# A change to a kernel

A Trainium2 kernel in raw Bass. Each change is traced through the code before it is run; then its result is given, and at the end why.

## The inputs

From the reference program:

~~~python
D_MODEL = 1024
BATCH = 1
SEQ = 512
DEPTH = 1
ROPE_THETA = 10000.0
EPS = 1e-6
Q_BLOCK = 128
MLA_HEADS = 4
MLA_Q_RANK = 256
MLA_KV_RANK = 256
MLA_NOPE_DIM = 128
MLA_ROPE_DIM = 64
MLA_V_DIM = 128
DIFF_HEADS = 4
DIFF_QK_DIM = 64
DIFF_V_DIM = 2 * DIFF_QK_DIM
MIX_WIDTH = MLA_HEADS * MLA_V_DIM + DIFF_HEADS * DIFF_V_DIM
IN_SPLITS = (MLA_Q_RANK, MLA_KV_RANK, MLA_ROPE_DIM,
             DIFF_HEADS * 2 * DIFF_QK_DIM, DIFF_HEADS * 2 * DIFF_QK_DIM, DIFF_HEADS * DIFF_V_DIM)
IN_COLS = sum(IN_SPLITS)
N_GROUPS = 4
EXPERTS_PER_GROUP = 8
N_EXPERTS = N_GROUPS * EXPERTS_PER_GROUP
TOP_K = 2
D_EXPERT = 512
MOE_BLOCK = 128
MEM_LEN = 256
HEAD_DIM = 64
N_HEADS = D_MODEL // HEAD_DIM
N_KV_GROUPS = 4
HEADS_PER_GROUP = N_HEADS // N_KV_GROUPS
CMP_BLOCK = 32
CMP_STRIDE = 16
SEL_BLOCK = 64
SEL_TOP_N = 16
WINDOW = 512
SEL_Q_CHUNK = 16
CONV_CH = D_MODEL
CONV_WIDTH = 31
X_HEADS = 4
X_HEAD_DIM = D_MODEL // X_HEADS
D_FF = int(math.ceil(8 * D_MODEL / 3 / 256)) * 256
def setup_inputs(seed=0):
    out = dict(first_inputs(seed))
    for name, value in second_inputs(seed + 1).items():
        if name != "x":
            out[name + "_2"] = value
    return out
def setup_inputs(seed=0):
    import zlib
    import numpy as np
    out = dict(_drawn_inputs(seed))
    spreads = {}
    factors = {'norm1_g': 8.0,
     'q_a_norm_g': 8.0,
     'kv_a_norm_g': 8.0,
     'lambda_q1': 8.0,
     'lambda_q2': 3.873,
     'subln_g': 8.0,
     'norm2_g': 3.931,
     'b_router_group': 6.704,
     'b_router_expert': 7.667,
     'norm_mix_g_2': 6.523,
     'conv_dw_b_2': 12.44,
     'conv_ln_g_2': 23.568,
     'conv_ln_b_2': 22.421,
     'cmp_pos_2': 3.44,
     'norm_x_g_2': 182.685,
     'norm_ffn_g_2': 11.589,
     'final_norm_g_2': 22.832}
    for name, (base, spread) in spreads.items():
        noise = np.random.default_rng([zlib.crc32(name.encode()), seed]).standard_normal(out[name].shape)
        drawn = base * np.exp(spread * noise) if base else spread * noise
        out[name] = __import__('jax').numpy.asarray(drawn.astype(out[name].dtype))
    for name, factor in factors.items():
        out[name] = (out[name] * factor).astype(out[name].dtype)
    return out
~~~

## The kernel

This version passes the check below. Parts that the changes do not touch are left out, as marked.

~~~python
from contextlib import ExitStack
import concourse.bass as bass
from concourse import mybir
F32 = mybir.dt.float32
F32R = mybir.dt.float32r
I32 = mybir.dt.int32
ALU = mybir.AluOpType
ACT = mybir.ActivationFunctionType
AX = mybir.AxisListType.X
P = 128
S = 512
TT = S // P
D = 1024
KT = D // P
EPS = 1e-6
C = 512
SLOT = KT * C
N_DENSE_SLOTS = 4
N_SLOTS = 6
# ... lines 20 to 23 left out
N_EXP = 32
D_EXP = 512
CAP = 64
N_PAIR = N_EXP // 2
N_OVER = 15
N_BLOCKS = N_PAIR + N_OVER
WEIGHTED_BANKS = [0, 1, 3, 6, 7, 2, 4, 5]
# ... lines 31 to 40 left out
K2_COS, K2_SIN, K2_LT, K2_IOTA, K2_TOK, K2_ANTI, K2_N = 0, 128, 384, 512, 640, 644, 772
# ... lines 42 to 49 left out
FIRST = {}
# ... lines 51 to 53 left out
    FIRST[stage] = len(GROUPS)
# ... lines 55 to 107 left out
def emptied(engine, g):
    return sum(e == engine for e in GROUPS[:g + 1])
# ... lines 110 to 153 left out
MORE_SEMS = (["h_ready", "ada_half", "mod_biased", "tile_high", "tile_low", "cmp_read", "extras_loaded", "gates_high", "gates_low", "half_used", "tiles_emptied0", "tiles_emptied1", "tiles_emptied2", "tiles_emptied3", "w_high", "w_low", "x_high",   "x_kept_low",
                "sq_used", "onehot_loaded", "bias_rows_ready", "bias_stored", "pads_set", "conv_ready", "centred", "squared",
              "ln_var_ready", "ln_std_ready", "ln_scaled", "conv_act_ready", "cmp_bias_loaded", "cmp_scores_full",
# ... lines 157 to 167 stand in the diff
    ctx = ExitStack()
    with ctx:
        def sb(name, shape, dt=F32):
            return ctx.enter_context(nc.sbuf_tensor(name, shape, dt))
        def sem(name):
            return ctx.enter_context(nc.semaphore(name))
        def dram(name, shape, dt=F32):
            return nc.dram_tensor(name, shape, dt, kind="Internal").ap()
# ... lines 176 to 180 left out
        slots = sb("slots", [P, N_SLOTS * SLOT])
        area = sb("area", [P, 22016])
        X = sb("X", [P, TT, D])
        late = sb("late", [P, 1024])
        k1 = sb("k1", [P, K1_N])
        cols = sb("cols", [P, V_N])
        ones = sb("ones", [P, P])
# ... lines 188 to 194 stand in the diff
        def slot(i):
            return slots[:, i * SLOT:(i + 1) * SLOT]
        def A(off, n, *dims):
            v = area[:, off:off + n]
            return v.rearrange("p (a b) -> p a b", a=dims[0]) if dims else v
        def E(off, n, *dims):
            v = slots[:, 4 * SLOT + off:4 * SLOT + off + n]
            return v.rearrange("p (a b) -> p a b", a=dims[0]) if dims else v
        def AR(off, n, *dims):
            piece, at = (area0_r, 0) if off < 4096 else (area1_r, 4096) if off < 8432 else (area2_r, 8432)
            v = piece[:, off - at:off - at + n]
            return v.rearrange("p (a b) -> p a b", a=dims[0]) if dims else v
# ... lines 207 to 214 left out
        ID = k1[:, K1_ID:K1_ID + P]
# ... lines 216 to 219 left out
        IOTA = late[:, K2_IOTA:K2_TOK]
# ... lines 221 to 226 left out
        gate1, shift2, scale2, gate2 = (A(4096 + i * D, D) for i in range(4))
# ... lines 228 to 240 left out
        ada_acc = E(2048, 2048, 4)
# ... lines 242 to 266 left out
        FGB = A(19968, D)
        WR = A(18944, 512, KT)
        LO = A(4096, 1024, 8)
        HI = A(19456, 8 * N_BLOCKS, 8)
        XG = A(0, 2048, 2)
        XT = [A(2048, 1024, KT), A(3072, 1024, KT)]
        SG = A(4096, 1024, 2)
# ... lines 274 to 283 stand in the diff
        BROW = A(15400, NG)
        XN4 = A(8432, 4096, TT)
# ... lines 286 to 334 left out
        GT = A(8432, FT * C, FT)
        SA = A(19696, 2048, 4)
# ... lines 337 to 343 stand in the diff
                 "ssq_ready", "var_ready", "std_ready", "xn_ready", "xpose_full", "bank6_emptied", "bank7_emptied",
                 "latent_var", "latent_std", "latents_ready", "rope_ready",
# ... lines 346 to 354 left out
        emptied_sem = {"act": s["act_emptied"], "dve": s["dve_emptied"]}
        block = ctx.enter_context(nc.Block())
        def at_least(engine, semaphore, value):
            if not isinstance(value, int) or value > 0:
                engine.wait_ge(semaphore, value)
        def RS(off, n):
            return A(16384 + off, n)
        def RM(t):
            return RS(672 + 32 * t, 32)
        def R3(off, *dims):
            return bass.AP(area, 16384 + off, [[22016, P]] + [list(d) for d in dims])
# ... lines 366 to 380 left out
        def _(sp):
            def chunk(c, loads):
                prev = before(c)
                if 0 <= prev < 4:
                    sp.wait_ge(s["ada_acc"], prev + 1)
                elif prev >= len(CHUNK_LAST):
                    sp.wait_ge(s["ff_used"], 2 * (prev - len(CHUNK_LAST) + 1))
# ... lines 388 to 399 left out
            sp.dma_start(X[:], io["x"][0].rearrange("(t p) d -> p t d", p=P)).then_inc(s["x_loaded"], 16)
# ... lines 401 to 406 left out
            sp.dma_start(late[:, 0:K2_N], io["k2"]).then_inc(s["consts"], 16)
# ... lines 408 to 417 left out
            chunk(CHUNK_NO["dv"], [(0, w_in[:, :, 1600:2112])])
            ada(4)
# ... lines 420 to 429 stand in the diff
            sp.dma_start(FGB, io["final_norm_g"].partition_broadcast(P)).then_inc(s["router_loaded"], 16)
            sp.dma_start(WR, io["w_router"]).then_inc(s["router_loaded"], 16)
# ... lines 432 to 434 left out
            def expert_weight(i, w, e, loaded):
                k, n = w.shape[2], w.shape[3]
                sp.dma_start((slot(i) if isinstance(i, int) else i).rearrange("p (a k n) -> p a k n", a=1, k=k),
                             w[:, bass.ds(e, 1), :, :]).then_inc(loaded, 16)
# ... lines 439 to 447 left out
            for t in range(TT):
                sp.wait_ge(s["h2_ready"], t + 1)
                sp.dma_start(h2_dram[t * P:(t + 1) * P, :], H2[:, t, :]).then_inc(s["h2_stored"], 16)
            sp.wait_ge(s["xpose_full"], XP["norm2"] + KT)
            sp.wait_ge(s["h2_stored"], 64)
            for side in range(2):
                expert_weight(GATE1[side], wg, 1 + N_PAIR * side, s["second_gate_loaded"])
            def gate_weights(p):
                sp.wait_ge(s["gate_full"], 1 if isinstance(p, int) else p)
                expert_weight(0, wg, p, s["gate_loaded"])
                expert_weight(1, wg, p + N_PAIR, s["gate_loaded"])
            def up_and_down_weights(p):
# ... lines 460 to 462 left out
                sp.wait_ge(s["down_full"], 2 * p)
# ... lines 464 to 471 left out
            sp.wait_ge(s["down_full"], 2 * N_PAIR)
            sp.wait_ge(s["ctl_ready"], 1)
            n_over = sp.value_load(ctl[0:1, N_OVER:N_OVER + 1], min_val=0, max_val=N_OVER)
            with sp.If(n_over > 0):
                with sp.Fori(0, N_OVER) as j:
                    sp.wait_ge(s["down_full"], 2 * N_PAIR + 2 * j)
# ... lines 478 to 481 left out
                sp.wait_ge(s["down_full"], 2 * N_PAIR + 2 * N_OVER)
# ... lines 483 to 554 left out
        def _(pe):
# ... lines 556 to 566 left out
            def accumulate(out, pairs):
                for n, (lhsT, rhs) in enumerate(pairs):
                    last = nc.tensor.matmul(out, lhsT, rhs, start=(n == 0), stop=(n == len(pairs) - 1))
                return last
# ... lines 571 to 619 left out
            def transposes(n, pieces):
                if n >= 2:
                    pe.wait_ge(xpose_emptied[n % 2], n // 2)
                for c0, src in pieces:
                    rows = src.shape[1]
# ... lines 625 to 775 left out
            def sub_sums(h):
                pe.wait_ge(s["sub_squares"], h + 1)
                accumulate(banks[4 + h][:, :], [(ones[:, :], SUBS[:, h, :])]).then_inc(s["sub_full"], 1)
# ... lines 779 to 789 left out
            pe.wait_ge(s["router_loaded"], 48)
# ... lines 791 to 804 left out
            pe.wait_ge(s["dve_emptied"], emptied("dve", FIRST["router_raw"]))
# ... lines 806 to 809 left out
            pe.wait_ge(s["onehot_ready"], 1)
# ... lines 811 to 814 left out
            accumulate(bank[0:32, 128:129], [(RM(u), ones[:, 0:1]) for u in range(TT)]).then_inc(s["proj_done"], 1)
            pe.wait_ge(s["onehot_ready"], 2)
            bank = bank_of(FIRST["over"])
            over = RS(1056, 1)[0:32, :].to_broadcast([32, P])
            accumulate(bank[:, 0:32], [(over, LT[0:32, 0:32])])
            accumulate(bank[:, 32:64], [(over, ID[0:32, 0:32])]).then_inc(s["proj_done"], 1)
            pe.wait_ge(s["onehot_ready"], 3)
            accumulate(bank_of(FIRST["slots"])[:, 0:N_BLOCKS], [(LO[:, n, :], HI[:, n, :]) for n in range(8)]
# ... lines 823 to 831 stand in the diff
                pe.wait_ge(s[f"xg_loaded{b}"], 16 * (it + 1))
                at_least(pe, s["xt_ready"], 2 * p)
                rows = XG[:, b, :].rearrange("q (p k) -> q k p", k=KT)
                for half in range(2):
# ... lines 836 to 841 stand in the diff
                for which, loaded_sem, full_sem in ((0, "gate_loaded", "gate_full"), (1, "up_loaded", "up_full")):
                    second_gate = isinstance(p, int) and p == 1 and which == 0
                    if second_gate:
                        pe.wait_ge(s["second_gate_loaded"], 32)
                    else:
                        pe.wait_ge(s[loaded_sem], 32 * p + 32 if which or isinstance(p, int) and p == 0 else 32 * p)
                    w = [(GATE1[side] if second_gate else slot(2 * which + side)).rearrange("p (k n) -> p k n", k=KT)
                         for side in range(2)]
                    for k in range(KT):
                        for side in range(2):
# ... lines 852 to 861 stand in the diff
                last.then_inc(s["at_full"], 1)
            def moe_down(p, b):
                pe.wait_ge(s["at_ready"], p + 1)
                pe.wait_ge(s["down_loaded"], 32 * p + 32)
                w = [slot(4 + side).rearrange("p (k n) -> p k n", k=4) for side in range(2)]
                for half in range(2):
                    at_least(pe, s["y_ready"], 2 * p - 1 + half)
                    for k in range(4):
                        for side in range(2):
                            piece = slice(CAP * side, CAP * side + CAP)
                            last = nc.tensor.matmul(banks[4 + half][piece, :], AT[b][:, k, piece],
                                                    w[side][:, k, half * C:(half + 1) * C], start=k == 0, stop=k == 3)
                    last.then_inc(s["down_full"], 1)
            def moe_step(it, r):
                p = 2 * it + r
                moe_up(p, r)
                moe_transpose_x(p + 1, it + r, 1 - r)
                moe_transpose_a(p, r)
                moe_down(p, r)
# ... lines 881 to 891 left out
            def weighted_rows(n, selection, y):
                half, t = n // TT, n % TT
                return nc.tensor.matmul(banks[WEIGHTED_BANKS[n]][:, :], selection[:, t * P:(t + 1) * P],
                                        y[:, half * C:(half + 1) * C], start=True, stop=True)
            pe.wait_ge(s["ctl_ready"], 1)
            n_over = pe.value_load(ctl[0:1, N_OVER:N_OVER + 1], min_val=0, max_val=N_OVER)
            with pe.If(n_over > 0):
                pe.wait_ge(s["y_ready"], 2 * N_PAIR)
                with pe.Fori(0, N_OVER) as j:
# ... lines 901 to 918 left out
                    for k in range(4):
                        last = nc.tensor.transpose(banks[7][:, k * P:(k + 1) * P], a_rows[:, k, :], ID)
                    last.then_inc(s["ov_bank_full"], 1)
                    pe.wait_ge(s["ov_at_ready"], j + 1)
                    w = slot(2).rearrange("p (k n) -> p k n", k=4)
                    for half in range(2):
                        accumulate(banks[4 + half][:, :],
                                   [(AT[0][:, k, :], w[:, k, half * C:(half + 1) * C]) for k in range(4)]
# ... lines 927 to 938 stand in the diff
                split_feature_major(f"glu_a{n}", hTS)
            for n in range(2):
# ... lines 941 to 955 left out
            pe.wait_ge(s["act_emptied"], emptied("act", FIRST["gh"] + 3))
# ... lines 957 to 984 left out
            pe.wait_ge(s["act_emptied"], emptied("act", FIRST["cmp1"] + 3))
# ... lines 986 to 997 left out
            pe.wait_ge(s["act_emptied"], emptied("act", FIRST["cmp2"] + 1))
# ... lines 999 to 1009 left out
            def nsa_scores(u):
# ... lines 1011 to 1014 left out
                for a in range(2):
                    rows = slice(64 * a, 64 * a + 64)
# ... lines 1017 to 1147 left out
        def _(act):
            steps = [0]
            def then(ins):
                steps[0] += 1
                ins.then_inc(s["act_step"], 1)
                act.wait_ge(s["act_step"], steps[0])
# ... lines 1154 to 1219 left out
            act.wait_ge(s["act_emptied"], emptied("act", FIRST["toep"] + 2))
            act.dma_start(g_dram, BROW[0:NH, :]).then_inc(s["bias_stored"], 16)
            act.wait_ge(s["norm1_ready"], 1)
            for t in range(TT):
                nc.scalar.activation(XN1[:, t, :], X[:, t, :], ACT.Copy, scale=rstd[:, t:t + 1]).then_inc(s["xn_ready"], 1)
# ... lines 1225 to 1227 left out
            for t in range(TT):
                bank = full(FIRST["c"] + t)
                nc.scalar.activation(Z[:, t, :], bank[:, :], ACT.Copy)
                for half in range(2):
                    piece = slice(256 * half, 256 * half + 256)
# ... lines 1233 to 1287 left out
            def split_head(h):
                if h < 4:
                    act.wait_ge(s["pv_emptied"], h + 1)
# ... lines 1291 to 1297 stand in the diff
                    act.wait_ge(s["max_ready"], n + 1)
                    if 4 <= n < 20:
# ... lines 1300 to 1320 left out
            norm_columns("norm2", h2T, A2, B2)
            act.wait_ge(s["router_exp_in"], 1)
# ... lines 1323 to 1329 stand in the diff
                    if half == 0:
                        at_least(act, s["up_full"], p - 1)
                    nc.scalar.activation(XT[b][:, 4 * half:4 * half + 4, :],
                                         banks[6 + half][:, :].rearrange("p (k n) -> p k n", k=4), ACT.Copy
                                         ).then_inc(s["xt_ready"], 1)
            def moe_silu(p, b):
# ... lines 1336 to 1349 stand in the diff
            with act.Fori(1, N_PAIR // 2 - 1) as it:
                moe_step(it, 0)
# ... lines 1352 to 1357 stand in the diff
                with act.Fori(0, N_OVER) as j:
                    for half in range(2):
# ... lines 1360 to 1415 left out
            act.wait_ge(s["act_emptied"], emptied("act", FIRST["pos"] + 1))
# ... lines 1417 to 1563 left out
        def _(dve):
            steps = [0]
            def then(ins):
                steps[0] += 1
                ins.then_inc(s["dve_step"], 1)
                dve.wait_ge(s["dve_step"], steps[0])
# ... lines 1570 to 1646 left out
                nc.vector.tensor_tensor(r4, swapped, sin, ALU.mult).then_inc(s["dve_emptied"], 1)
# ... lines 1648 to 1684 left out
            for t in range(TT):
                for half in range(2):
                    piece = slice(256 * half, 256 * half + 256)
# ... lines 1688 to 1744 left out
            def residual(stage, gate):
                for n in range(8):
                    g = FIRST[stage] + n
                    half, t = n // 4, n % 4
                    piece = slice(half * C, half * C + C)
# ... lines 1750 to 1771 left out
            nc.vector.tensor_scalar(RS(416, C), full(FIRST["router_raw"])[:, :], col(V_BR, 0), None, ALU.add
                                    ).then_inc(s["dve_emptied"], 1)
# ... lines 1774 to 1780 left out
            DM, XE, DEN, RD = 1280, 1284, 1288, 1292
            EID, RANK, OSA, OV, BLK, HI8, LO8, D8, T8 = range(1296, 1368, 8)
# ... lines 1783 to 1802 left out
            by_expert(672, 32).then_inc(s["onehot_ready"], 1)
            nc.vector.tensor_tensor(R3(144, [4, 4], [1, 4]), G3, per_token(GM, 4), ALU.subtract
                                    ).then_inc(s["dve_emptied"], 1)
            dve.wait_ge(s["dve_emptied"], emptied("dve", FIRST["router"]))
            nc.vector.memset(RS(1372, 1), 0.0).then_inc(s["router_exp_in"], 1)
            nc.vector.tensor_tensor(RS(DM, 4), RS(M2, 4), RS(M1, 4), ALU.subtract).then_inc(s["router_exp_in"], 1)
# ... lines 1809 to 1818 left out
            nc.vector.tensor_reduce(RS(1056, 1)[0:32, :], RS(1060, 4)[0:32, :], AX, ALU.add).then_inc(s["onehot_ready"], 1)
# ... lines 1820 to 1822 left out
            nc.vector.tensor_reduce(RS(RANK, 8), R3(800, [32, 8], [1, 32]), AX, ALU.add).then_inc(s["dve_emptied"], 1)
            dve.wait_ge(s["dve_emptied"], emptied("dve", FIRST["rank"]))
# ... lines 1825 to 1840 left out
            then(nc.vector.tensor_tensor(RS(HI8, 8), RS(T8, 8), RS(PAIR, 8), ALU.add))
            then(nc.vector.tensor_tensor(HI, bass.AP(late, K2_IOTA, [[1024, P], [0, 8], [1, N_BLOCKS]]),
                                         R3(HI8, [1, 8], [0, N_BLOCKS]), ALU.is_equal))
            nc.vector.tensor_tensor(HI.rearrange("p (a t) n -> p a t n", a=2), HI.rearrange("p (a t) n -> p a t n", a=2),
                                    bass.AP(late, K2_TOK, [[1024, P], [0, 2], [1, 4], [0, N_BLOCKS]]), ALU.mult
                                    ).then_inc(s["onehot_ready"], 1)
# ... lines 1847 to 1853 stand in the diff
            dve.wait_ge(s["router_exp_out"], 2)
# ... lines 1855 to 1868 stand in the diff
            J1, J2 = R3(1400, [32, N_OVER], [1, 32]), R3(1400 + 32 * N_OVER, [32, N_OVER], [1, 32])
            j7 = bass.AP(late, K2_IOTA, [[1024, P], [1, N_OVER], [0, 32]])
            then(nc.vector.tensor_tensor(RS(1216, 32), RS(1184, 32), RS(1216, 32), ALU.add))
            then(nc.vector.tensor_tensor(J1, R3(1184, [0, N_OVER], [1, 32]), j7, ALU.is_le))
            then(nc.vector.tensor_tensor(J2, R3(1216, [0, N_OVER], [1, 32]), j7, ALU.is_gt))
            then(nc.vector.tensor_tensor(J1, J1, J2, ALU.mult))
            then(nc.vector.tensor_tensor(J1, J1, bass.AP(late, K2_IOTA, [[1024, P], [0, N_OVER], [1, 32]]), ALU.mult))
# ... lines 1876 to 1884 stand in the diff
                at_least(dve, s["down_full"], 2 * p - 2)
                nc.vector.tensor_copy(AT[b], banks[2][:, :].rearrange("p (k n) -> p k n", k=4)
                                      ).then_inc(s["at_ready"], 1)
            def moe_multiply(p, b):
                dve.wait_ge(s["silu_ready"], p + 1)
                dve.wait_ge(s["up_full"], p + 1)
# ... lines 1891 to 1938 stand in the diff
                    eq8 = OV_EQ.rearrange("p (a n) -> p a n", a=8)
                    nc.vector.tensor_tensor(eq8, bass.AP(late, K2_IOTA, [[1024, P], [0, 8], [1, P]]),
                                            bass.AP(small, 244, [[320, P], [1, 8], [0, P]]), ALU.is_equal
                                            ).then_inc(s["ov_vector_step"], 1)
                    dve.wait_ge(s["ov_vector_step"], 13 * j + 2)
                    nc.vector.tensor_tensor(eq8, eq8, bass.AP(wts, 0, [[2 * TT, P], [1, 8], [0, P]]), ALU.mult
# ... lines 1945 to 1950 left out
                    dve.wait_ge(s["ov_bank_full"], 9 * j + 1)
                    nc.vector.tensor_copy(OV_WSEL, banks[3][:, :])
                    nc.vector.tensor_copy(AT[0], banks[7][:, :].rearrange("p (k n) -> p k n", k=4)
                                          ).then_inc(s["ov_at_ready"], 1)
# ... lines 1955 to 1961 stand in the diff
                        add_weighted(n).then_inc(s["ov_vector_step"], 1)
                dve.wait_ge(s["ov_vector_step"], 13 * N_OVER)
            for n in range(2 * TT):
                dve.wait_ge(s["weighted_full"], n + 1)
                ins = add_weighted(n)
# ... lines 1967 to 1982 left out
            def gate_glu(c):
                dve.wait_ge(s["act_emptied"], emptied("act", FIRST[f"glu_g{c // 4}"] + c % 4))
                nc.vector.tensor_tensor(V[:, c, PAD:VW_], full(FIRST[f"glu_a{c // 4}"] + c % 4)[:, :], V[:, c, PAD:VW_],
                                        ALU.mult).then_inc(s["dve_emptied"], 1)
# ... lines 1987 to 1989 left out
            for c in range(0, KT, 2):
                if c == 0 or c == 4:
                    dve.wait_ge(s["dve_emptied"], emptied("dve", FIRST[f"glu_a{c // 4}"] + 3))
# ... lines 1993 to 2017 left out
            nc.vector.memset(small[:, 154:155], 0.0).then_inc(s["dve_emptied"], 1)
            nc.vector.tensor_scalar(RSQ, full(FIRST["ln_var"])[:, :], EPS, None, ALU.add).then_inc(s["dve_emptied"], 1)
            dve.wait_ge(s["dve_emptied"], emptied("dve", FIRST["ln_var"]))
            nc.vector.memset(small[:, 154:155], 0.0).then_inc(s["ln_var_ready"], 1)
# ... lines 2022 to 2037 left out
            for i in range(TT):
                then(nc.vector.tensor_reduce(cm[i], p3[i], AX, ALU.max))
                nc.vector.tensor_tensor(p3[i], p3[i], by_head(i), ALU.subtract).then_inc(s["cmp_shifted"], 1)
# ... lines 2041 to 2051 left out
                nc.vector.tensor_tensor(GC[:, c, :], full(g)[:, :], GC[:, c, :], ALU.mult).then_inc(s["dve_emptied"], 1)
# ... lines 2053 to 2072 left out
            dve.wait_ge(s["dve_emptied"], emptied("dve", FIRST["pw"] + 7))
# ... lines 2074 to 2110 left out
            def x_low_outputs(h):
                for c in (2 * h, 2 * h + 1):
                    dve.wait_ge(s["x_kept"], c + 1)
# ... lines 2114 to 2128 left out
            for j in range(FT // 2):
                for n in range(2):
                    g = FIRST["ffin"] + 4 * j + 2 + n
                    dve.wait_ge(s["act_emptied"], emptied("act", g - 2))
                    nc.vector.tensor_tensor(GT[:, 2 * j + n, :], full(g)[:, :], SA[:, (2 * j + n) % 4, :], ALU.mult
                                            ).then_inc(s["dve_emptied"], 1)
            for t in range(TT):
                for half in range(2):
                    dve.wait_ge(s["ff_full"], 2 * t + half + 1)
                    piece = slice(half * C, half * C + C)
                    ins = nc.vector.tensor_tensor(X[:, t, piece], banks[2 * t + half][:, :], X[:, t, piece], ALU.add)
                ins.then_inc(s["x_ff"], 1)
            dve.wait_ge(s["fg2_loaded"], 16)
            final_norm(FG2)
        @block.gpsimd
        def _(pool):
            nc.gpsimd.memset(RB[32:33, :], 8 * NEG).then_inc(s["pads_set"], 1)
            pool.wait_ge(s["consts"], 48)
            for j in range(4, 12):
# ... lines 2148 to 2155 stand in the diff
                    m = lows[0]
                    pool.wait_ge(s["w_high"], m + 1)
                    nc.gpsimd.tensor_tensor(low_half(m), raw_half(m), high_half(m), ALU.subtract
                                            ).then_inc(s["w_low"], 1)
                    lows[0] += 1
            def low_tile(number, low, whole, high):
                pool.wait_ge(s["tile_high"], number)
                nc.gpsimd.tensor_tensor(low, whole, high, ALU.subtract).then_inc(s["tile_low"], 1)
# ... lines 2164 to 2181 left out
            pool.wait_ge(s["router_loaded"], 48)
            pool.wait_ge(s["proj_done"], FIRST["modcols2"] + 1)
            nc.gpsimd.tensor_scalar(scale2, scale2, 1.0, 1.0, ALU.mult, ALU.add).then_inc(s["pool_step"], 1)
            pool.wait_ge(s["pool_step"], 1)
            nc.gpsimd.tensor_tensor(scale2, scale2, G2B, ALU.mult).then_inc(s["pool_step"], 1)
            pool.wait_ge(s["pool_step"], 2)
            pool.wait_ge(s["xn_ready"], 2 * TT)
            for t in range(TT):
                nc.gpsimd.tensor_tensor(H2[:, t, :], XN2[:, t, :], scale2, ALU.mult).then_inc(s["pool_step"], 1)
                pool.wait_ge(s["pool_step"], 3 + t)
# ... lines 2192 to 2212 stand in the diff
                pool.wait_ge(s["xt_full"], 2 * N_PAIR)
                for j in range(N_OVER):
                    if j:
                        pool.wait_ge(s["ov_xt_full"], 2 * j)
                    nc.gpsimd.indirect_dma_start(out=XG[:, 0, :], out_offset=None, in_=h2_dram[:, :],
                                                 in_offset=bass.IndirectOffsetOnAxis(
                                                     ap=idx[:, N_PAIR + j:N_PAIR + j + 1], axis=0)
# ... lines 2220 to 2226 left out
            nc.gpsimd.tensor_tensor(WGS[1], WG, WGS[0], ALU.subtract).then_inc(s["gates_low"], 1)
# ... lines 2228 to 2324 left out
~~~

## The check

Each version is built for the chip and then run in the instruction-level simulator with its race detector on. The run must end, and the outputs must be finite and agree with the reference within bounds. A version can fail by a data race, a semaphore race, a deadlock, NaN or inf, wrong values, a read of memory that it has not written, or a refusal by the build. The simulator fills memory that was never written with NaN and refuses most reads of bytes that still belong to an earlier tile.

## Change 1, to the kernel above

~~~diff
--- before.py
+++ after.py
@@ -157,11 +157,11 @@
               "cmp_shifted", "cmp_exp", "cmp_probs", "cmp_t_full", "cmp_t_ready", "bias_loaded0", "bias_loaded1",
               "nsa_full", "nsa_scored", "nsa_exp", "nsa_rcp", "nsa_probs", "nsa_t_full", "nsa_t_ready0", "nsa_t_ready1",
               "nsa_out", "nsa_kept", "mem_loaded", "x_full", "x_scored", "x_exp", "x_rcp", "x_probs", "x_t_full",
-              "x_t_ready", "x_out", "x_kept", "ff_used", "ff_full", "x_ff", "fg2_loaded", "router_loaded", "zeros_set", "zeros_stored", "h2_ready", "h2_stored", "pool_step", "router_exp_in", "router_exp_out", "onehot_ready",
+              "x_t_ready", "x_out", "x_kept", "ff_used", "ff_full", "x_ff", "fg2_loaded", "router_loaded", "h2_ready", "h2_stored", "pool_step", "router_exp_in", "router_exp_out", "onehot_ready",
               "ctl_ready", "gate_full", "up_full", "down_full", "xt_full", "xt_ready", "silu_ready",
               "a_ready", "at_full", "at_ready", "y_ready", "weighted_full", "x_moe", "x_final"]
-             + ["gate_loaded", "second_gate_loaded", "up_loaded", "down_loaded"] + [f"{n}{b}" for n in ("xg_loaded", "y_stored") for b in range(2)]
-             + [f"yg_loaded{n}" for n in range(4)]
+             + ["gate_loaded", "second_gate_loaded", "up_loaded", "down_loaded"] + [f"{n}{b}" for n in ("xg_loaded",) for b in range(2)]
+             + ["selected", "y_high", "y_low", "rows_full", "rows_added"]
              + ["ov_" + n for n in ("loaded", "gathered", "xt_full", "xt_ready", "up_full", "silu_ready", "a_ready",
                                     "bank_full", "at_ready", "vector_step")])
 def build(nc, io):
@@ -188,7 +188,8 @@
         ones_d = sb("ones_d", [P, P])
         ctl = sb("ctl", [P, N_OVER + 1], I32)
         idx = sb("idx", [P, N_BLOCKS], I32)
-        dest = sb("dest", [P, 2 * TT], I32)
+        slot_token = sb("slot_token", [P, N_BLOCKS])
+        slot_weight = sb("slot_weight", [P, N_BLOCKS])
         wts = sb("wts", [P, 2, TT])
         small = sb("small", [P, 320])
         banks = [ctx.enter_context(nc.psum_tensor(f"bank{i}", [P, C], F32)) for i in range(8)]
@@ -274,10 +275,11 @@
         AA = A(5120, 1024, 2)
         AT = [A(6144, 512, 4), A(6656, 512, 4)]
         GATE1 = [A(8192, SLOT), A(8192 + SLOT, SLOT)]
-        Y = A(16384, 2048, 2)
-        YG = [A(8192 + i * D, D) for i in range(8)]
-        EQ, SELECT, WSEL = A(18432, 1024), A(19456, C), A(18432, C)
-        OV_EQ, OV_SEL, OV_WSEL = A(8192, 1024), A(9216, C), A(9728, C)
+        Y, Y_LOW, Y_HIGH = A(17408 - D, D), AR(17408 - D, D), AR(17408, D)
+        HI_WEIGHT = A(19704, 8 * N_BLOCKS, 8)
+        IOTA4 = A(18944, C)
+        SELECT = [AR(7168, C), AR(7168 + C, C)]
+        OV_EQ, OV_SEL, OV_WSEL, OV_Y = A(8192, 1024), A(9216, C), A(9728, C), A(10240, D)
         last_dest = small[:, 244:252]
         OH = A(14336, NG)
         RB = A(16450, NH)
@@ -337,7 +339,6 @@
         FG2 = A(4096, D)
         g_dram = dram("bias_falling", [NH, NG])
         h2_dram = dram("h2_rows", [S, D])
-        ys_dram = dram("expert_rows", [N_BLOCKS * P, D])
         names = ["w_loaded0", "w_loaded1", "w_loaded2", "w_loaded3", "cols_loaded", "x_loaded", "consts",
                  "proj_done", "act_emptied", "dve_emptied", "ones_set", "ada_acc", "norm1_ready",
                  "act_step", "dve_step", "csil_ready",
@@ -420,10 +421,6 @@
             chunk(CHUNK_NO["up"], [(0, w3(io["w_q_up"][0])), (2 * 768, w3(io["w_kv_up"][0]))])
             for n in range(2):
                 chunk(CHUNK_NO["wo"] + n, [(0, w_out[:, :, n * C:(n + 1) * C])])
-            sp.wait_ge(s["zeros_set"], 1)
-            sp.dma_start(ys_dram[(N_PAIR - 1) * P:, :].rearrange("(b p) d -> p b d", p=P),
-                         bass.AP(slots, 3 * SLOT, [[N_SLOTS * SLOT, P], [0, N_OVER + 1], [1, D]])
-                         ).then_inc(s["zeros_stored"], 16)
             sp.wait_ge(s["pv_emptied"], 8)
             sp.wait_ge(s["sub_ready"], 4)
             sp.dma_start(G2B, io["norm2_g"][0].partition_broadcast(P)).then_inc(s["router_loaded"], 16)
@@ -823,9 +820,8 @@
                        ).then_inc(s["proj_done"], 1)
             pe.wait_ge(s["onehot_ready"], 4)
             bank = bank_of(FIRST["select"])
-            for t in range(TT):
-                last = nc.tensor.transpose(bank[:, t * P:(t + 1) * P], SELECT[:, t * P:(t + 1) * P], ID)
-            last.then_inc(s["proj_done"], 1)
+            accumulate(bank[:, 0:N_BLOCKS], [(LO[:, n, :], HI_WEIGHT[:, n, :]) for n in range(8)]
+                       ).then_inc(s["proj_done"], 1)
             all_emptied(FIRST["select"] + 1)
             transposed_emptied(XP["norm2"] + KT)
             def moe_transpose_x(p, it, b):
@@ -836,6 +832,21 @@
                     for k in range(4):
                         last = nc.tensor.transpose(banks[6 + half][:, k * P:(k + 1) * P], rows[:, 4 * half + k, :], ID)
                     last.then_inc(s["xt_full"], 1)
+            ROW_BANKS = [3, 2]
+            def expert_rows(out, n, b):
+                half, t = n // TT, n % TT
+                piece = slice(half * C, (half + 1) * C)
+                chosen = SELECT[b][:, t * P:(t + 1) * P]
+                nc.tensor.matmul(out, chosen, Y_HIGH[:, piece], start=True, stop=False)
+                return nc.tensor.matmul(out, chosen, Y_LOW[:, piece], start=False, stop=True)
+            def rows_before(p, n, b):
+                half, t = n // TT, n % TT
+                if n == 0:
+                    pe.wait_ge(s["selected"], p)
+                if t == 0:
+                    pe.wait_ge(s["y_low"], 2 * p - 1 + half)
+                at_least(pe, s["rows_added"], 8 * p - 9 + n)
+                expert_rows(banks[ROW_BANKS[n % 2]][:, :], n, 1 - b).then_inc(s["rows_full"], 1)
             def moe_up(p, b):
                 pe.wait_ge(s["xt_ready"], 2 * p + 2)
                 at_least(pe, s["a_ready"], p)
@@ -852,10 +863,14 @@
                             piece = slice(CAP * side, CAP * side + CAP)
                             last = nc.tensor.matmul(banks[which][piece, :], XT[b][:, k, piece], w[side][:, k, :],
                                                     start=k == 0, stop=k == KT - 1)
-                    last.then_inc(s[full_sem], 1)
+                        if k == KT - 1:
+                            last.then_inc(s[full_sem], 1)
+                        if k % 2 and not (isinstance(p, int) and p == 0):
+                            rows_before(p, TT * which + k // 2, b)
             def moe_transpose_a(p, b):
                 pe.wait_ge(s["a_ready"], p + 1)
                 at_least(pe, s["at_ready"], p)
+                at_least(pe, s["rows_added"], 8 * p)
                 rows = AA[:, b, :].rearrange("q (p k) -> q k p", k=4)
                 for k in range(4):
                     last = nc.tensor.transpose(banks[2][:, k * P:(k + 1) * P], rows[:, k, :], ID)
@@ -927,12 +942,13 @@
                                    ).then_inc(s["down_full"], 1)
                     pe.wait_ge(s["ov_vector_step"], 13 * j + 5)
                     for n in range(2 * TT):
-                        weighted_rows(n, OV_WSEL, Y[:, 0, :]).then_inc(s["ov_bank_full"], 1)
+                        weighted_rows(n, OV_WSEL, OV_Y).then_inc(s["ov_bank_full"], 1)
                 pe.wait_ge(s["ov_vector_step"], 13 * N_OVER)
+            pe.wait_ge(s["selected"], N_PAIR)
             for n in range(2 * TT):
                 if n % TT == 0:
-                    pe.wait_ge(s["y_ready"], 2 * N_PAIR - 1 + n // TT)
-                weighted_rows(n, WSEL, Y[:, 1, :]).then_inc(s["weighted_full"], 1)
+                    pe.wait_ge(s["y_low"], 2 * N_PAIR - 1 + n // TT)
+                expert_rows(banks[WEIGHTED_BANKS[n]][:, :], n, 1).then_inc(s["weighted_full"], 1)
             split_norm_transposes("mix", XN4)
             for n in range(2):
                 split_feature_major(f"glu_g{n}", hTS, later_columns=None if n else "mix")
@@ -1291,7 +1307,7 @@
                 else:
                     act.wait_ge(s["sub_ready"], h - 3)
                 if h == 0:
-                    act.wait_ge(s["zeros_stored"], 16)
+                    act.wait_ge(s["ada_acc"], 12)
                 nc.scalar.activation(WOS[0][:, h, :], mixT[:, h, :], ACT.Copy).then_inc(s["tile_high"], 1)
             for t in range(32):
                 for n in range(first_score(t), first_score(t + 1)):
@@ -1323,7 +1339,6 @@
             nc.scalar.activation(RS(144, 16), RS(144, 16), ACT.Exp).then_inc(s["router_exp_out"], 1)
             act.wait_ge(s["router_exp_in"], 2)
             nc.scalar.activation(RS(1284, 4), RS(1280, 4), ACT.Exp).then_inc(s["router_exp_out"], 1)
-            rows = ys_dram.rearrange("(b p) d -> p b d", p=P)
             def moe_keep_x(p, b):
                 for half in range(2):
                     act.wait_ge(s["xt_full"], 2 * p + 1 + half)
@@ -1336,14 +1351,17 @@
                 act.wait_ge(s["gate_full"], p + 1)
                 at_least(act, s["a_ready"], p - 1)
                 nc.scalar.activation(SG[:, b, :], banks[0][:, :], ACT.Silu).then_inc(s["silu_ready"], 1)
-            def moe_store(p, b):
-                act.wait_ge(s["y_ready"], 2 * p + 2)
-                act.dma_start(rows[:, bass.ds(p, 1), :], Y[:, b:b + 1, :]).then_inc(s[f"y_stored{b}"], 16)
+            def moe_high_y(p):
+                at_least(act, s["rows_full"], 8 * p)
+                for half in range(2):
+                    act.wait_ge(s["y_ready"], 2 * p + 1 + half)
+                    piece = slice(half * C, (half + 1) * C)
+                    nc.scalar.activation(Y_HIGH[:, piece], Y[:, piece], ACT.Copy).then_inc(s["y_high"], 1)
             def moe_step(it, r):
                 p = 2 * it + r
                 moe_silu(p, r)
                 moe_keep_x(p + 1, 1 - r)
-                moe_store(p, r)
+                moe_high_y(p)
             moe_keep_x(0, 0)
             moe_step(0, 0)
             moe_step(0, 1)
@@ -1352,6 +1370,7 @@
                 moe_step(it, 1)
             moe_step(N_PAIR // 2 - 1, 0)
             moe_silu(N_PAIR - 1, 1)
+            moe_high_y(N_PAIR - 1)
             act.wait_ge(s["ctl_ready"], 1)
             n_over = act.value_load(ctl[0:1, N_OVER:N_OVER + 1], min_val=0, max_val=N_OVER)
             with act.If(n_over > 0):
@@ -1847,7 +1866,6 @@
             nc.vector.tensor_copy(RS(1184, 64), over[:, 0:64]).then_inc(s["dve_emptied"], 1)
             then(nc.vector.scalar_tensor_tensor(RS(D8, 8), RS(HI8, 8), float(P), RS(LO8, 8), ALU.mult, ALU.add))
             nc.vector.tensor_scalar(last_dest, RS(D8, 8), -float(P * (N_PAIR - 1)), None, ALU.add)
-            nc.vector.tensor_copy(dest[:, :], RS(D8, 8))
             dve.wait_ge(s["router_exp_out"], 1)
             then(nc.vector.tensor_reduce(RS(GSUM, 4), R3(144, [4, 4], [1, 4]), AX, ALU.add))
             then(nc.vector.reciprocal(RS(GP, 4), RS(GSUM, 4)))
@@ -1855,14 +1873,11 @@
             then(nc.vector.tensor_scalar(RS(DEN, 4), RS(XE, 4), 1.0, None, ALU.add))
             then(nc.vector.reciprocal(RS(RD, 4), RS(DEN, 4)))
             then(nc.vector.tensor_tensor(wts[:, 0, :], RS(GP, 4), RS(RD, 4), ALU.mult))
-            nc.vector.tensor_tensor(wts[:, 1, :], wts[:, 0, :], RS(XE, 4), ALU.mult)
-            def selection(dest, eq, sel):
-                then(nc.vector.tensor_tensor(eq.rearrange("p (a n) -> p a n", a=8),
-                                             bass.AP(late, K2_IOTA, [[1024, P], [0, 8], [1, P]]),
-                                             bass.AP(small, 244, [[320, P], [1, 8], [0, P]]), ALU.is_equal))
-                then(nc.vector.tensor_tensor(eq.rearrange("p (a n) -> p a n", a=8), eq.rearrange("p (a n) -> p a n", a=8),
-                                             bass.AP(wts, 0, [[2 * TT, P], [1, 8], [0, P]]), ALU.mult))
-                return nc.vector.tensor_tensor(sel, eq[:, 0:C], eq[:, C:2 * C], ALU.add)
+            then(nc.vector.tensor_tensor(wts[:, 1, :], wts[:, 0, :], RS(XE, 4), ALU.mult))
+            then(nc.vector.tensor_tensor(HI_WEIGHT, bass.AP(late, K2_IOTA, [[1024, P], [0, 8], [1, N_BLOCKS]]),
+                                         R3(HI8, [1, 8], [0, N_BLOCKS]), ALU.is_equal))
+            nc.vector.tensor_tensor(HI_WEIGHT, HI_WEIGHT, bass.AP(wts, 0, [[2 * TT, P], [1, 8], [0, N_BLOCKS]]), ALU.mult
+                                    ).then_inc(s["onehot_ready"], 1)
             dve.wait_ge(s["dve_emptied"], emptied("dve", FIRST["over"]))
             bank = full(FIRST["slots"])
             nc.vector.tensor_copy(idx[:, :], bank[:, 0:N_BLOCKS]).then_inc(s["dve_emptied"], 1)
@@ -1876,9 +1891,12 @@
             then(nc.vector.tensor_reduce(RS(OVER_OF, N_OVER), J1, AX, ALU.add))
             nc.vector.tensor_copy(ctl[:, 0:N_OVER], RS(OVER_OF, N_OVER))
             then(nc.vector.tensor_copy(ctl[:, N_OVER:N_OVER + 1], RS(1216 + 31, 1)))
-            selection(last_dest, EQ, SELECT).then_inc(s["onehot_ready"], 1)
+            for t in range(TT):
+                nc.vector.tensor_scalar(IOTA4[:, t * P:(t + 1) * P], IOTA, float(t * P), None, ALU.add)
             bank = full(FIRST["select"])
-            nc.vector.tensor_copy(WSEL, bank[:, :]).then_inc(s["dve_emptied"], 1)
+            nc.vector.tensor_copy(slot_weight[:, :], bank[:, 0:N_BLOCKS]).then_inc(s["dve_emptied"], 1)
+            dve.wait_ge(s["dve_emptied"], emptied("dve", FIRST["slots"]))
+            then(nc.vector.tensor_copy(slot_token[:, :], idx[:, :]))
             nc.vector.memset(small[:, 154:155], 0.0).then_inc(s["ctl_ready"], 1)
             def moe_keep_a(p, b):
                 dve.wait_ge(s["at_full"], p + 1)
@@ -1891,48 +1909,34 @@
                 at_least(dve, s["at_full"], p - 1)
                 nc.vector.tensor_tensor(AA[:, b, :], banks[1][:, :], SG[:, b, :], ALU.mult
                                         ).then_inc(s["a_ready"], 1)
-            def moe_keep_y(p, it, b):
-                at_least(dve, s[f"y_stored{b}"], 16 * it)
+            def moe_select(p, b):
+                nc.vector.tensor_scalar(SELECT[b], IOTA4, slot_token[:, p:p + 1], None, ALU.is_equal
+                                        ).then_inc(s["selected"], 1)
+            def moe_keep_y(p):
                 for half in range(2):
                     dve.wait_ge(s["down_full"], 2 * p + 1 + half)
                     piece = slice(half * C, (half + 1) * C)
-                    nc.vector.tensor_tensor(Y[:, b, piece], banks[4 + half][:, :], gate2[:, piece], ALU.mult
-                                            ).then_inc(s["y_ready"], 1)
-            def moe_step(it, r):
-                p = 2 * it + r
-                moe_multiply(p, r)
-                moe_keep_a(p, r)
-                moe_keep_y(p, it, r)
-            moe_step(0, 0)
-            moe_step(0, 1)
-            with dve.Fori(1, N_PAIR // 2 - 1) as it:
-                moe_step(it, 0)
-                moe_step(it, 1)
-            def expert_rows(t):
-                dve.wait_ge(s[f"yg_loaded{t}"], 32)
-                for a in range(2):
-                    then(nc.vector.scalar_tensor_tensor(X[:, t, :], YG[2 * t + a], wts[:, a, t:t + 1], X[:, t, :],
-                                                        ALU.mult, ALU.add))
-            def add_weighted(n):
+                    nc.vector.scalar_tensor_tensor(Y[:, piece], banks[4 + half][:, :], slot_weight[:, p:p + 1],
+                                                   gate2[:, piece], ALU.mult, ALU.mult).then_inc(s["y_ready"], 1)
+            def add_rows(n, bank):
                 half, t = n // TT, n % TT
                 piece = slice(half * C, (half + 1) * C)
-                return nc.vector.tensor_tensor(X[:, t, piece], X[:, t, piece], banks[WEIGHTED_BANKS[n]][:, :], ALU.add)
-            moe_step(N_PAIR // 2 - 1, 0)
-            p, it = N_PAIR - 1, N_PAIR // 2 - 1
-            moe_multiply(p, 1)
-            moe_keep_a(p, 1)
-            expert_rows(0)
-            expert_rows(1)
-            dve.wait_ge(s["y_stored1"], 16 * it)
-            for half in range(2):
-                dve.wait_ge(s["down_full"], 2 * p + 1 + half)
-                piece = slice(half * C, (half + 1) * C)
-                nc.vector.tensor_tensor(Y[:, 1, piece], banks[4 + half][:, :], gate2[:, piece], ALU.mult
-                                        ).then_inc(s["y_ready"], 1)
-                expert_rows(2 + half)
+                return nc.vector.tensor_tensor(X[:, t, piece], X[:, t, piece], bank[:, :], ALU.add)
+            def add_weighted(n):
+                return add_rows(n, banks[WEIGHTED_BANKS[n]])
+            for p in range(N_PAIR):
+                if p:
+                    at_least(dve, s["rows_added"], 8 * p - 8)
+                    for n in range(2 * TT):
+                        dve.wait_ge(s["rows_full"], 8 * p - 7 + n)
+                        add_rows(n, banks[(3, 2)[n % 2]]).then_inc(s["rows_added"], 1)
+                moe_multiply(p, p % 2)
+                moe_keep_a(p, p % 2)
+                moe_select(p, p % 2)
+                moe_keep_y(p)
+            dve.wait_ge(s["rows_added"], 8 * N_PAIR - 8)
             n_over = dve.value_load(ctl[0:1, N_OVER:N_OVER + 1], min_val=0, max_val=N_OVER)
             with dve.If(n_over > 0):
-                dve.wait_ge(s["y_stored0"], 16 * N_PAIR // 2)
                 with dve.Fori(0, N_OVER) as j:
                     nc.vector.tensor_scalar(last_dest, last_dest, -float(P), None, ALU.add).then_inc(s["ov_vector_step"], 1)
                     dve.wait_ge(s["ov_vector_step"], 13 * j + 1)
@@ -1955,7 +1959,7 @@
                     for half in range(2):
                         dve.wait_ge(s["down_full"], 2 * N_PAIR + 2 * j + 1 + half)
                         piece = slice(half * C, (half + 1) * C)
-                        nc.vector.tensor_tensor(Y[:, 0, piece], banks[4 + half][:, :], gate2[:, piece], ALU.mult
+                        nc.vector.tensor_tensor(OV_Y[:, piece], banks[4 + half][:, :], gate2[:, piece], ALU.mult
                                                 ).then_inc(s["ov_vector_step"], 1)
                     for n in range(2 * TT):
                         dve.wait_ge(s["ov_bank_full"], 9 * j + 2 + n)
@@ -2148,8 +2152,6 @@
                 pool.wait_ge(s["act_emptied"], emptied("act", ADA_GROUP[j]))
                 nc.gpsimd.tensor_tensor(modb[:, j - 4, :], modb[:, j - 4, :], BADA[:, j - 4, :], ALU.add
                                         ).then_inc(s["mod_biased"], 1)
-            pool.wait_ge(s["ada_acc"], 11)
-            nc.gpsimd.memset(slot(3)[:, 0:D], 0.0).then_inc(s["zeros_set"], 1)
             lows = [0]
             def low_weights(upto_half):
                 while lows[0] < upto_half:
@@ -2192,21 +2194,22 @@
                 nc.gpsimd.tensor_tensor(H2[:, t, :], H2[:, t, :], shift2, ALU.add).then_inc(s["h2_ready"], 1)
             pool.wait_ge(s["dve_emptied"], emptied("dve", FIRST["slots"]))
             pool.wait_ge(s["h2_stored"], 64)
-            for p in range(N_PAIR):
+            def gather_rows(p):
                 if p >= 2:
                     pool.wait_ge(s["xt_full"], 2 * (p - 1))
                 nc.gpsimd.indirect_dma_start(out=XG[:, p % 2, :], out_offset=None, in_=h2_dram[:, :],
                                              in_offset=bass.IndirectOffsetOnAxis(ap=idx[:, p:p + 1], axis=0)
                                              ).then_inc(s[f"xg_loaded{p % 2}"], 16)
-            pool.wait_ge(s["zeros_stored"], 16)
-            pool.wait_ge(s["y_stored0"], 16 * N_PAIR // 2)
-            pool.wait_ge(s["y_stored1"], 16 * (N_PAIR // 2 - 1))
-            for n in range(2 * TT):
-                t, a = n // 2, n % 2
-                nc.gpsimd.indirect_dma_start(out=YG[n], out_offset=None, in_=ys_dram[:, :],
-                                             in_offset=bass.IndirectOffsetOnAxis(ap=dest[:, 4 * a + t:4 * a + t + 1],
-                                                                                 axis=0)
-                                             ).then_inc(s[f"yg_loaded{t}"], 16)
+            for p in range(3):
+                gather_rows(p)
+            for p in range(N_PAIR):
+                if p + 3 < N_PAIR:
+                    gather_rows(p + 3)
+                for half in range(2):
+                    pool.wait_ge(s["y_high"], 2 * p + 1 + half)
+                    piece = slice(half * C, (half + 1) * C)
+                    nc.gpsimd.tensor_tensor(Y_LOW[:, piece], Y[:, piece], Y_HIGH[:, piece], ALU.subtract
+                                            ).then_inc(s["y_low"], 1)
             pool.wait_ge(s["ctl_ready"], 1)
             n_over = pool.value_load(ctl[0:1, N_OVER:N_OVER + 1], min_val=0, max_val=N_OVER)
             with pool.If(n_over > 0):
~~~

### Trace

1. Diff in order.
- Semaphores: drops `zeros_*`, `y_stored*`, `yg_loaded*`; adds `selected`, `y_high`, `y_low`, `rows_full`, `rows_added`.
- SBUF tensors: `dest` goes; `slot_token` and `slot_weight` [128, 31] arrive.
- Area views: `Y`/`Y_LOW` 16384–17408, `Y_HIGH` 17408–18432, `HI_WEIGHT` 19704–19952, `IOTA4` 18944–19456, `SELECT` 7168–7680 and 7680–8192, `OV_Y` 10240–11264.
- `ys_dram` and the SP zero store go.
- PE: the select stage becomes a slot-weight product; `rows_before` runs inside `moe_up` on banks 3 and 2; the tail uses `expert_rows`.
- ACT: `zeros_stored` becomes `ada_acc` 12; the row store becomes `moe_high_y`.
- DVE: `HI_WEIGHT`, `IOTA4`, `slot_weight`, `slot_token`; `moe_select`, a single-buffer `moe_keep_y`, and an unrolled loop with `add_rows`.
- Pool: the memset and final gathers go; `y_low` subtractions arrive.

2. Slot weights. `HI_WEIGHT` ends at 19704 + 248 = 19952, below `FGB` at 19968, and starts where `HI` ends (19456 + 248). It is built from `HI8` and `wts`; `then` waits after the second `wts` row and after the `is_equal`. Its multiply is the fourth `onehot_ready` increment, and PE waits for 4. `slot_weight` is copied after `full(FIRST["select"])`. `slot_token` reads `idx` after a wait on `dve_emptied`. These close.

3. Does `IOTA4` overwrite live data? It covers `WR`, 18944–19456, last used by the router products, whose result DVE has already drained. Its own four writes are followed by `then(... slot_token ...)`, which waits on a later DVE completion before any `moe_select`. `J1` and `J2` of the router scratch end at 16384 + 1400 + 960 = 18744, below it. No clash.

4. `Y` reuse. DVE writes `Y` for p=1 only after `rows_full` reaches 8, since its n=7 trip waits 8·1−7+7 = 8, so PE has finished with `Y_LOW` and `Y_HIGH` of p=0. ACT waits `rows_full` ≥ 8p before writing `Y_HIGH`. Pool subtracts in place after `y_high` 2p+1+half, which follows ACT's read of `Y`. PE waits `y_low` 2p−1+half: 1 and 2 at p=1, 15 and 16 at p=8, 29 and 30 at p=15. The tail waits 31 and 32. Ordered.

5. Banks 3 and 2. At p=1, n=0 and n=1 wait on −1 and 0, so on nothing; n=2 waits `rows_added` 1, which frees bank 3. At p=2, n=0 waits 7, meaning n=6 of the previous trip was added; n=1 waits 8. `moe_transpose_a` writes bank 2 after `rows_added` 8p. The next trip's n=1 write follows `at_ready` p, already met in `moe_down(p-1)`. Closed.

6. Can the loop lock? For p=1, PE's row products need `selected` 1 and `y_low` 1. Those come from DVE's p=0 trip, ACT's `moe_high_y(0)` after `moe_keep_x(1)`, and Pool. `moe_keep_x(1)` needs the transposes issued before `moe_transpose_a(0)`, and `moe_down(0)` needs no row of p=1. DVE then adds eight rows while PE alternates them with gate and up products, and the multiply waits for `up_full` 2. Pool issues three gathers first; gather p=3 waits `xt_full` 4, the transposes of p=1, which come before the p=0 down product. No cycle shows.

7. Removed waits. `zeros_stored` ordered ACT's `WOS[0]` write after the slot 3 store; that store and memset are both gone, leaving `ada_acc` 12 in their place. The lines that increment `ada_acc` are left out, so the count 12 cannot be confirmed; the removed Pool wait took 11 for the same slot.

8. `SELECT` at 7168–8192: which tensor owns those bytes during the expert loop? `gate1, shift2, scale2, gate2 = (A(4096 + i * D, D) for i in range(4))` gives gate1 at 4096, shift2 at 5120, scale2 at 6144 and gate2 at 4096 + 3072 = 7168 through 8191. `LO`/`SG` reuse gate1, `AA` reuses shift2, `AT` (6144–7168) reuses scale2, and `GATE1` starts at 8192. The former layout therefore left gate2 untouched. `AR(7168, C)` takes `area1_r` at offset 3072, and its base is 4096. The lines that create `area1_r` are left out. However, `AR` uses area offsets throughout, and Pool's subtraction counts on `Y_LOW` having `Y`'s offset. A second copy would also not fit: slots take 96 KiB and area 86 KiB of the 224 KiB partition. `SELECT[0]` is therefore gate2 columns 0–511 and `SELECT[1]` is columns 512–1023.

9. Is gate2 still read after that write? `moe_keep_y` computes `scalar_tensor_tensor(Y[:, piece], banks[4 + half], slot_weight[:, p:p+1], gate2[:, piece], ...)` for every p, right after `moe_select(p, p % 2)`. At p=0, `moe_select` writes 7168–7680 with one-hot values, then half 0 reads the same range as the gate. At p=1, half 1 meets the same fate. From p=1 on, both halves of the gate are one-hot tables. Nothing reloads gate2 in the printed loop.

10. Is the write ordered with the read? At p=0 the only wait between them is `down_full` 1. PE's `moe_down(0)` waits `at_ready` 1, which `moe_keep_a` increments before `moe_select` is issued, and `down_loaded`. The `selected` increment is waited on only by PE, in `rows_before(1)`, which comes after `moe_down(0)`. No path runs from completion of the select to the gate read. Both run on VectorE; the Trainium skill's VectorE page states that the drain does not make a same-engine read-after-write safe without a semaphore. The kernel itself puts `then` on the writer of many such pairs.

11. Weighing. The overlap in steps 8 to 10 is met on the first expert pair on every schedule: an unordered write and read of gate2's bytes, inside the loop, well before any output is compared. Even if the engine order were accepted, the expert contribution would be scaled by one-hot values and the result would be wrong. The race is met first, so a data race report is forecast, with wrong values as the second possibility.

Verdict before the run: it fails with a data race (chance of passing: 4 in 100).

### Result

The version read memory that it had not written, or went out of bounds.

~~~text
RuntimeError: Attempt to read data for sbuf tensor area (id: 14) accessed memory that's potentially conflicting with
  - area1_r (line 178, 
~~~

## Trying a fix

Steps 8 to 10 found it: `SELECT`, likely through `area1_r`, takes over 7168–8192, which `moe_keep_y` still reads through `area` as `gate2`. The cut message names exactly `area` and `area1_r`. `SELECT` needs ranges unused by the expert loop: 18432–18944 and 19456–19968.

~~~diff
--- before.py
+++ after.py
@@ -279,5 +279,5 @@
         HI_WEIGHT = A(19704, 8 * N_BLOCKS, 8)
         IOTA4 = A(18944, C)
-        SELECT = [AR(7168, C), AR(7168 + C, C)]
+        SELECT = [AR(19456, C), AR(18432, C)]
         OV_EQ, OV_SEL, OV_WSEL, OV_Y = A(8192, 1024), A(9216, C), A(9728, C), A(10240, D)
         last_dest = small[:, 244:252]
~~~

`gate2` stays intact. DVE waits for the select product, the last reader of `HI` and `HI_WEIGHT`, before the first table covers them; the second lies above `Y_HIGH`, over spent router scratch, and below `IOTA4`. It takes the range where `WSEL` lived until the tail. The length of `area2_r`, the left-out users of 19456–19968 and a race hidden by the first fault are the remaining risks. Chance of passing: 81 in 100.

The patched version was refused by the build.

~~~text
IndexError: slice (Some(11024), Some(11536), None) for dimension 1 is out of range [0, 11264] for [128, 11264]
  line 2325, in kernel: build(nc, io)
  line 281, in build: SELECT = [AR(19456, C), AR(18432, C)]
  line 206, in AR: v = piece[:, off - at:off - at + n]
~~~

### A second try, on top of the first

The run shows the first patch fell short: the build refused it, so its cause was not tested. `AR` subtracts 8432, so `AR(19456, C)` asks for 11024 to 11536 of a view 11264 columns wide. `area2_r` thus ends at area offset 19696, 272 columns short of 19968. `AR(18432, C)` ends at 10512 and fits. Both selection tables must lie below 19696 without touching `gate2`. The room is 18432–19456, of which `IOTA4` holds the upper half; `IOTA4` is taken by `A`, which reaches 19968, so it can exchange places. But 19456–19968 holds `HI` and `HI_WEIGHT`, and the latter is read by PE until the select product. The `IOTA4` writes must therefore follow `full(FIRST["select"])`, where they now precede it.

~~~diff
--- before.py
+++ after.py
@@ -278,6 +278,6 @@
         Y, Y_LOW, Y_HIGH = A(17408 - D, D), AR(17408 - D, D), AR(17408, D)
         HI_WEIGHT = A(19704, 8 * N_BLOCKS, 8)
-        IOTA4 = A(18944, C)
-        SELECT = [AR(19456, C), AR(18432, C)]
+        IOTA4 = A(19456, C)
+        SELECT = [AR(18432 + C, C), AR(18432, C)]
         OV_EQ, OV_SEL, OV_WSEL, OV_Y = A(8192, 1024), A(9216, C), A(9728, C), A(10240, D)
         last_dest = small[:, 244:252]
@@ -1892,7 +1892,7 @@
             nc.vector.tensor_copy(ctl[:, 0:N_OVER], RS(OVER_OF, N_OVER))
             then(nc.vector.tensor_copy(ctl[:, N_OVER:N_OVER + 1], RS(1216 + 31, 1)))
+            bank = full(FIRST["select"])
             for t in range(TT):
                 nc.vector.tensor_scalar(IOTA4[:, t * P:(t + 1) * P], IOTA, float(t * P), None, ALU.add)
-            bank = full(FIRST["select"])
             nc.vector.tensor_copy(slot_weight[:, :], bank[:, 0:N_BLOCKS]).then_inc(s["dve_emptied"], 1)
             dve.wait_ge(s["dve_emptied"], emptied("dve", FIRST["slots"]))
~~~

The tables end at column 11024 of 11264, so the build accepts them, and `gate2` keeps its values. `IOTA4` ends where `FGB` begins and is written after PE has read `HI_WEIGHT`; the `then` on `slot_token` still follows it. `SELECT[0]` covers `WR`, long spent. Left-out users of these ranges, or a race that the first refusal hid, remain possible. Chance of passing: 84 in 100.

The patched version passed the check.

The run confirms that the placement passes: both tables fit `area2_r`, and `gate2` keeps its bytes. The patch cures the fault and keeps all of the change, moving only `SELECT`, `IOTA4` and its writes. No run tested the later position of those writes alone, so its need rests on PE's read of `HI_WEIGHT`. The patched version was not run on a chip. No other view printed here overlaps `gate2` in the loop. One sentence of the first try was inexact: the select product reads only `HI_WEIGHT`, while `HI` is last read by the slots product, which PE issues before it.

## Why change 1 failed

The rule comes from the stated check: most reads are refused where their bytes still belong to another tensor. Before the change `SELECT` was `A(19456, C)`, so gate2 was neither overwritten nor renamed. The message is cut before it names an instruction, but `SELECT` is the only new view that `AR` places below 8432, and the version that moves it out of `gate2` passed. A chip would be harmed by the code's own arithmetic (not run): from p = 1, both halves of the gate would be 0/1 tables.

The trace in hindsight. Steps 8 and 9 found the cause. Step 10 is right that no wait between the two covers the select's completion. The ranking in step 11 went wrong: "an unordered write and read of gate2's bytes" was taken as what the checker reports first, and the other names of those bytes were not weighed. Step 8 had already written that `SELECT` takes `area1_r`, while `gate2` comes from `A`, that is `area`. The check's own words, a refusal to read bytes that still belong to an earlier tile, fit that pair on every schedule, ordered or not. Step 11 kept only wrong values as the second possibility and never listed the refused read.

The missing semaphore in step 10 is a real concern on VectorE by the Trainium skill, but no run shows that the detector would report it. It concerns the same pair, so the patched version does not have it: there `SELECT` lies outside gate2. The counts in steps 4 and 5 and the sizes in step 8 recount correctly.

To carry over. When a change places a new buffer by offset in a shared area, list every view still read there, and note the tensor name each side uses: a read under one name of bytes written under another can be refused by the checker before any race is reported.
